# A change to a kernel

A Trainium2 kernel in Tile. Each change is traced through the code before it is run; then its result is given, and at the end why.

## The inputs

From the reference program:

~~~python
D_MODEL = 1024
BATCH = 1
SEQ = 128
DEPTH = 2
DEC_BATCH = 1
DEC_SEQ = 256
PAST_LEN = 128
GRID_W = 64
N_MOD = 9
FFN_DIM = 2816
EPS = 1e-6
GLA_HEADS = 4
GLA_DK = 64
GLA_DV = 128
GLA_GATE_RANK = 16
GLA_TAU = 16.0
GLA_CHUNK = 64
FN_GROUPS = 4
FN_CH = 128
SWA_HEADS = 16
SWA_KV_HEADS = 4
SWA_GROUP = SWA_HEADS // SWA_KV_HEADS
SWA_HD = 64
WINDOW = 128
ATTN_BLOCK = 128
ROPE_BASE = 10000.0
GLA_QK = GLA_HEADS * GLA_DK
GLA_V = GLA_HEADS * GLA_DV
FN_W = FN_GROUPS * FN_CH
L0_SPLITS = (GLA_QK, 2 * GLA_QK, 2 * GLA_QK + GLA_V, 2 * GLA_QK + 2 * GLA_V,
             2 * GLA_QK + 2 * GLA_V + GLA_GATE_RANK, 2 * GLA_QK + 2 * GLA_V + 2 * GLA_GATE_RANK)
L0_IN_DIM = L0_SPLITS[-1] + FN_W
L0_MIX = GLA_V + FN_W
SWA_Q = SWA_HEADS * SWA_HD
SWA_KV = SWA_KV_HEADS * SWA_HD
L1_IN_DIM = SWA_Q + 2 * SWA_KV
kernel_name = "hybrid_diffusion_gla_fnet_swa_step"
_drawn_inputs = setup_inputs
def setup_inputs(seed: int = 0) -> dict:
    key = jax.random.key(seed)
    ks = jax.random.split(key, 32)
    D = D_MODEL
    n = lambda k, shape, s: jax.random.normal(k, shape, jnp.float32) * s
    return {
        "x_prompt": n(ks[0], (BATCH, SEQ, D), 1.0),
        "x_sample": n(ks[1], (DEC_BATCH, DEC_SEQ, D), 1.0),
        "state_l0_gla_fwd": n(ks[2], (DEC_BATCH, GLA_HEADS, GLA_DK, GLA_DV), 0.3),
        "state_l0_gla_bwd": n(ks[3], (DEC_BATCH, GLA_HEADS, GLA_DK, GLA_DV), 0.3),
        "cache_l1_k": n(ks[4], (DEC_BATCH, PAST_LEN, SWA_KV_HEADS, SWA_HD), 1.0),
        "cache_l1_v": n(ks[5], (DEC_BATCH, PAST_LEN, SWA_KV_HEADS, SWA_HD), 1.0),
        "c": n(ks[6], (DEC_BATCH, D), 1.0),
        "c_ctx": n(ks[7], (D,), 1.0),
        "mod_w": n(ks[8], (DEPTH, D, N_MOD * D), 0.5 * D ** -0.5),
        "mod_b": n(ks[9], (DEPTH, N_MOD * D), 0.02),
        "norm_g": 1.0 + n(ks[10], (DEPTH, 3, D), 0.05),
        "ffn_w1": n(ks[11], (DEPTH, 2, D, FFN_DIM), D ** -0.5),
        "ffn_w3": n(ks[12], (DEPTH, 2, D, FFN_DIM), D ** -0.5),
        "ffn_w2": n(ks[13], (DEPTH, 2, FFN_DIM, D), FFN_DIM ** -0.5),
        "l0_w_in": n(ks[14], (D, L0_IN_DIM), D ** -0.5),
        "l0_w_gf": n(ks[15], (GLA_GATE_RANK, GLA_QK), GLA_GATE_RANK ** -0.5),
        "l0_b_gf": n(ks[16], (GLA_QK,), 0.1),
        "l0_w_gb": n(ks[17], (GLA_GATE_RANK, GLA_QK), GLA_GATE_RANK ** -0.5),
        "l0_b_gb": n(ks[18], (GLA_QK,), 0.1),
        "l0_g_head": 1.0 + n(ks[19], (GLA_DV,), 0.05),
        "l0_w_out": n(ks[20], (L0_MIX, D), L0_MIX ** -0.5),
        "l1_w_in": n(ks[21], (D, L1_IN_DIM), D ** -0.5),
        "l1_sink": n(ks[22], (SWA_KV_HEADS, SWA_GROUP), 0.5),
        "l1_w_out": n(ks[23], (SWA_Q, D), SWA_Q ** -0.5),
        "final_g": 1.0 + n(ks[24], (D,), 0.05),
    }
def setup_inputs(seed=0):
    import zlib
    import numpy as np
    out = dict(_drawn_inputs(seed))
    spreads = {}
    factors = {'state_l0_gla_fwd': 8.0,
     'state_l0_gla_bwd': 8.0,
     'cache_l1_k': 3.722,
     'cache_l1_v': 2.997,
     'l0_g_head': 8.0,
     'l1_sink': 47.719}
    for name, (base, spread) in spreads.items():
        noise = np.random.default_rng([zlib.crc32(name.encode()), seed]).standard_normal(out[name].shape)
        drawn = base * np.exp(spread * noise) if base else spread * noise
        out[name] = __import__('jax').numpy.asarray(drawn.astype(out[name].dtype))
    for name, factor in factors.items():
        out[name] = (out[name] * factor).astype(out[name].dtype)
    return out
~~~

## The kernel

This version passes the check below. Parts that the changes do not touch are left out, as marked.

~~~python
from contextlib import ExitStack
import numpy as np
import concourse.bass as bass
import concourse.tile as tile
from concourse import mybir
from concourse._compat import with_exitstack
F32 = mybir.dt.float32
F32R = mybir.dt.float32r
BF16 = mybir.dt.bfloat16
AF = mybir.ActivationFunctionType
ALU = mybir.AluOpType
AX = mybir.AxisListType
PSUM = bass.MemoryType.PSUM
P = 128
D = 1024
KD = D // P
TP, TS = 128, 256
T = TP + TS
FF = 2816
NFT = FF // P
NMOD = 9
EPS = 1e-6
TAU = 16.0
HD = 64
GROUPS = ((0, 0, TP), (1, TP, T))
TM = T + 2
TX = T + 4
TH = T + 16
MORE = {1: 2, 2: 3}
TURN = {3: 2, 5: 3}
LAG = 3
MOD_PACE = ((2, 0), (34, 42), (38, 42), (45, 48), (50, 48), (112, 120), (123, 120), (150, 128))
PSC = 0.125
NP_COLS = dict(modb=(0, 144), ng=(144, 192), fg=(192, 200), cc=(200, 216), bg=(216, 220), gh=(220, 221), sink=(221, 237))
NPAR = 237
@with_exitstack
def trunk(ctx, tc, a):
    nc = tc.nc
    act, dve, pool, pe = nc.scalar, nc.vector, nc.gpsimd, nc.tensor
    const = ctx.enter_context(tc.tile_pool(name="const", bufs=1))
    res = ctx.enter_context(tc.tile_pool(name="res", bufs=1))
    wts = ctx.enter_context(tc.tile_pool(name="wts", bufs=2))
    tmp = ctx.enter_context(tc.tile_pool(name="tmp", bufs=2))
    pso = ctx.enter_context(tc.tile_pool(name="pso", bufs=2, space=PSUM))
    psp = ctx.enter_context(tc.tile_pool(name="psp", bufs=3, space=PSUM))
    def one_bank(name):
        return pso.tile([P, 512], F32, tag="one", name=name)
    def two_banks(name):
        return psp.tile([P, 2, 512], F32, tag="two", name=name)
    def f(ap):
        return ap.bitcast(F32)
# ... lines 52 to 54 left out
    def after(ins, dep, reason="activation table runs"):
        tc.add_manual_dep(
            ins, dep.name,
            mybir.DependencyInfo(mybir.DependencyClass.NoSync, mybir.DependencyReason.DATA),
            reason=reason,
        )
    def actf(out, in_, func, kind, **kw):
        if table["set"] != kind:
            load = act.preload_act_table_set(sets[kind]).ins
            for dep in table["run"]:
                after(load, dep)
            table.update(set=kind, load=load, run=[])
        i = act.activation(out, in_, func, **kw)
        after(i.ins, table["load"])
        table["run"].append(i.ins)
        return i
    par = const.tile([P, NPAR], F32, name="par")
    nc.scalar.dma_start(par, a["params"])
    ident = const.tile([P, P], F32, name="ident")
    nc.scalar.dma_start(ident, a["ident"])
    x = res.tile([P, KD, T], F32, name="x")
    hh = res.tile([P, KD, TH], F32R, name="hh")
    hl = res.tile([P, KD, T], F32R, name="hl")
    def pcol(key):
        lo, hi = NP_COLS[key]
        return par[:, lo:hi]
    ones = const.tile([P, P], F32, name="ones")
    dve.memset(ones, 1.0 / D)
    ones_h = const.tile([P, P], F32, name="ones_h")
    dve.memset(ones_h, 1.0 / (P * 64))
    eps = const.tile([P, 1], F32, name="eps")
    dve.memset(eps, EPS)
    one = const.tile([P, 1], F32, name="one")
    dve.memset(one, 1.0)
    cs = const.tile([P, KD, 32], F32, name="cs")
    dve.memset(cs, 0.0)
    actf(cs[:, :, 0:2], pcol("cc").rearrange("p (c k) -> p k c", c=2), AF.Silu, "silu")
    mods = [[const.tile([P, KD, 2], F32, name=f"mods{l}_{v}") for v in range(NMOD)] for l in range(2)]
    def mod_fix(l, v, d0, d1):
        m = mods[l][v][:, d0:d1]
        if v % 3 == 1:
            g = pcol("ng")[:, (l * 3 + v // 3) * KD + d0 : (l * 3 + v // 3) * KD + d1]
            dve.scalar_tensor_tensor(
                m, m, 1.0, g.unsqueeze(2).broadcast_to([P, d1 - d0, 2]), op0=ALU.add, op1=ALU.mult
            )
        elif v in (2, 8):
            dve.tensor_scalar(m, m, 0.5, None, op0=ALU.mult)
    ready = {(0, 0), (0, 1)}
    def mod_bias(l, v):
        mb = pcol("modb")[:, (l * NMOD + v) * KD : (l * NMOD + v + 1) * KD]
        dve.tensor_tensor(mods[l][v], mods[l][v], mb.unsqueeze(2).broadcast_to([P, KD, 2]), op=ALU.add)
        mod_fix(l, v, 0, KD)
        ready.add((l, v))
    at = {"load": 0, "split": 0, "take": 0}
    cb = const.tile([P, 2, D], F32, name="cb")
    junk = const.tile([P, D], F32, name="junk")
    def mod_dots():
        for n in range(2, 2 * NMOD):
            l, v = divmod(n, NMOD)
            for d in range(KD):
                raw = wts.tile([P, D], F32, tag="modw", name=f"modw{l}_{v}_{d}", bufs=3)
# ... lines 116 to 126 left out
    done = [0]
    def pump():
        want = np.interp(at["take"], *zip(*MOD_PACE))
        while done[0] < want:
            next(dots)
            done[0] += 1
    def need(l, v):
        while (l, v) not in ready:
            next(dots)
            done[0] += 1
        return mods[l][v]
    def rsqrt(mean, n, name):
        lnv = tmp.tile([P, n], F32, tag="rs1", name=f"lnv_{name}", bufs=1)
        actf(lnv, mean, AF.Ln, "exp", bias=eps)
        r0 = tmp.tile([P, n], F32, tag="rs2", name=f"r0_{name}")
        by_act = actf(r0, lnv, AF.Exp, "exp", scale=-0.5).ins
        u = tmp.tile([P, n], F32, tag="rs3", name=f"u_{name}", bufs=1)
        dve.scalar_tensor_tensor(u, mean, EPS, r0, op0=ALU.add, op1=ALU.mult)
        dve.scalar_tensor_tensor(u, u, -0.5, r0, op0=ALU.mult, op1=ALU.mult)
        by_dve = dve.scalar_tensor_tensor(r0, u, 1.5, r0, op0=ALU.add, op1=ALU.mult).ins
        pace["rsqrt"] = (by_act, by_dve)
        return r0
    class Norm:
        def __init__(self, name):
            self.name, self.n = name, 0
            self.ssq = res.tile([P, T], F32, tag="ssq", name=f"ssq_{name}")
        def add(self, d):
            if self.n == 0:
                act.activation(self.ssq, x[:, d], AF.Square)
            else:
                sq = tmp.tile([P, T], F32, tag="sq", name=f"sq_{self.name}_{d}")
                act.activation(sq, x[:, d], AF.Square)
                pool.tensor_tensor(self.ssq, self.ssq, sq, op=ALU.add)
            self.n += 1
        def finish(self):
            mean = one_bank(f"mean_{self.name}")[:, :T]
            pe.matmul(mean, lhsT=ones, rhs=self.ssq, start=True, stop=True)
            self.r = rsqrt(mean, T, self.name)
    def split(hi, lo, src, behind=None):
        i = act.copy(hi, src).ins
        pace["last"] = dve.tensor_tensor(lo, src, f(hi), op=ALU.subtract).ins
        if behind:
            after(i, behind[0], "the norm before later weights")
            after(pace["last"], behind[1], "the norm before later weights")
    class Feed(Norm):
        def __init__(self, l, n):
            super().__init__(f"n{l}{n}")
            self.l, self.i = l, 3 * n
        def shifts(self, d0, d1):
            b = need(self.l, self.i)[:, d0:d1]
            need(self.l, self.i + 1)
            split(hh[:, d0:d1, T:TM], hh[:, d0:d1, TM:TX], b)
        def feed(self, d):
            sc = mods[self.l][self.i + 1][:, d]
            for c, t0, t1 in GROUPS:
                act.mul(hh[:, d, t0:t1], x[:, d, t0:t1], sc[:, c : c + 1])
                dve.scalar_tensor_tensor(
                    hl[:, d, t0:t1], x[:, d, t0:t1], sc[:, c : c + 1], f(hh[:, d, t0:t1]), op0=ALU.mult, op1=ALU.subtract
                )
    class Last(Norm):
        def __init__(self):
            super().__init__("final")
            self.rest, self.means = [], []
        def add(self, d):
            if d < KD - 1:
                super().add(d)
                return
            sq = tmp.tile([P, T], F32, tag="sq", name=f"sq_final_{d}")
            for c, t0, t1 in GROUPS:
                act.activation(sq[:, t0:t1], x[:, d, t0:t1], AF.Square)
            self.rest.append(sq)
        def feed(self, d):
            g = pcol("fg")[:, d : d + 1]
            if d < KD - 1:
                act.mul(x[:, d], x[:, d], g)
            else:
                dve.tensor_scalar(x[:, d], x[:, d], g, None, op0=ALU.mult)
        def finish(self):
            terms = [self.ssq] + self.rest
            for c, t0, t1 in GROUPS:
                mean = one_bank(f"mean_final{c}")[:, : t1 - t0]
                for n, t in enumerate(terms):
                    i = pe.matmul(mean, lhsT=ones, rhs=t[:, t0:t1], start=(n == 0), stop=(n == len(terms) - 1))
                    after(i.ins, pace["product"], "the last products before the means")
                self.means.append(mean)
        def put(self, c, t0, t1, pieces):
            r = rsqrt(self.means[c], t1 - t0, f"final{c}")
            for n, (d0, d1) in enumerate(pieces):
                xs = x[:, d0:d1, t0:t1]
                dve.tensor_tensor(xs, xs, r.unsqueeze(1).broadcast_to([P, d1 - d0, t1 - t0]), op=ALU.mult)
                (nc.sync, nc.scalar)[n % 2].dma_start(a["yT"][:, d0:d1, t0:t1], xs)
    stream = []
    def plan():
        def out(w, nk, key):
            i = 0
            for s in range(4):
                for k0 in range(0, nk, KD):
                    n = min(KD, nk - k0)
                    stream.append(((key, s, k0), w[:, i * 256 : (i + n) * 256], 256))
                    i += n
        def cols(src, key):
            stream.append((key, src, P))
        for l in range(2):
# ... lines 230 to 247 left out
    def load_to(n):
        while at["load"] < min(n, len(stream)):
            i = at["load"]
            src = stream[i][1]
            raws[i] = wts.tile([P, src.shape[-1]], F32, tag="raw", name=f"raw{i}", bufs=3)
            nc.sync.dma_start(raws[i], src)
            at["load"] += 1
    def split_to(n):
        while at["split"] < min(n, len(stream)):
# ... lines 257 to 261 left out
            for h in range(0, w, 1024):
                e = min(1024, w - h)
                hi = wts.tile([P, e], F32R, tag="whi", name=f"whi{i}_{h}", bufs=4)
                lo = wts.tile([P, e], F32R, tag="wlo", name=f"wlo{i}_{h}", bufs=4)
                split(hi, lo, raw[:, h : h + e], pace["rsqrt"] if i == 3 else None)
                parts_of[i].append((hi.rearrange("p (k m) -> p k m", m=m), lo.rearrange("p (k m) -> p k m", m=m)))
            at["split"] += 1
    def take(key, ahead=True):
        i = at["take"]
        assert stream[i][0] == key, (stream[i][0], key)
        if ahead:
            split_to(i + 2)
            load_to(i + 4)
        at["take"] += 1
        return parts_of.pop(i)
    def mm3(out, wh, wl, mh, ml, start, stop):
        first = pe.matmul(out, lhsT=wh, rhs=mh, start=start, stop=False)
        pe.matmul(out, lhsT=wh, rhs=ml, start=False, stop=False)
        pace["product"] = pe.matmul(out, lhsT=wl, rhs=mh, start=False, stop=stop).ins
        return first
    def mm3x(out, wh, wl, k):
        first = pe.matmul(out[:, :TX], lhsT=wh, rhs=hh[:, k, :TX], start=(k == 0), stop=False)
        pe.matmul(out[:, :T], lhsT=wh, rhs=hl[:, k], start=False, stop=False)
        pe.matmul(out[:, :TM], lhsT=wl, rhs=hh[:, k, :TM], start=False, stop=(k == KD - 1))
        return first
    def products(pp, u, by_tile=False):
        for m, k in [(m, k) for k in range(KD) for m in range(2)] if by_tile else [(m, k) for m in range(2) for k in range(KD)]:
            wh, wl = u[m]
            mm3x(pp[:, m], wh[:, k], wl[:, k], k)
    def shifted(pp, name):
        wb = tmp.tile([P, 2, 2], F32, tag="wb", name=f"{name}_wb")
        dve.reduce_sum(wb, pp[:, :, T:TX].rearrange("p a (h c) -> p a c h", h=2), axis=AX.X)
        return wb
    def spread(dst, pp, feed, name):
        wb = shifted(pp, name)
        dve.tensor_tensor(dst, pp[:, :, :T], feed.r.unsqueeze(1).broadcast_to([P, 2, T]), op=ALU.mult)
        for c, t0, t1 in GROUPS:
            dve.tensor_tensor(
                dst[:, :, t0:t1], dst[:, :, t0:t1], wb[:, :, c : c + 1].broadcast_to([P, 2, t1 - t0]), op=ALU.add
            )
    def project(key, feed, dst, name, pp=None):
        u = take(key)
        pp = two_banks(name) if pp is None else pp
        products(pp, u)
        spread(dst, pp, feed, name)
        pump()
    def project_out(nk, parts, l, v, nxt, name, shared=False, order=None):
        gate = need(l, v)
        def finish(acc, s, m):
            d = 2 * s + m
            for c, t0, t1 in GROUPS:
                dve.scalar_tensor_tensor(
                    x[:, d, t0:t1], acc[:, m, t0:t1], gate[:, d, c : c + 1], x[:, d, t0:t1], op0=ALU.mult, op1=ALU.add
                )
            nxt.add(d)
            if not shared:
                nxt.feed(d)
        for s in range(4):
            acc = two_banks(f"{name}_acc{s}")
            for k0 in range(0, nk, KD):
                n = min(KD, nk - k0)
                u = take((name, s, k0))
                ks = sorted(range(n), key=order.index) if order and s < 3 else range(n)
                end = k0 + n == nk
                apart = isinstance(nxt, Last) and s == 3 and end
                for m, k in [(m, k) for m in range(2) for k in ks] if apart else [(m, k) for k in ks for m in range(2)]:
                    mh, ml = parts(k0 + k)
                    wh, wl = u[k // 4]
                    cols = slice(m * P, m * P + P)
                    last = end and k == ks[-1]
                    mm3(acc[:, m, :T], wh[:, k % 4, cols], wl[:, k % 4, cols], mh, ml, k0 == 0 and k == ks[0], last)
                    if apart and last:
                        finish(acc, s, m)
                pump()
            if not apart:
                for m in range(2):
                    finish(acc, s, m)
        if shared:
            for d in range(KD):
                nxt.feed(d)
    def ffn(l, fi, feed, make_next, begun=()):
        name = f"ffn{l}{fi}"
        with tc.tile_pool(name=f"g_{name}", bufs=1) as gp:
            gh = gp.tile([P, NFT, T], F32R, name=f"gh_{name}")
            gl = gp.tile([P, NFT, T], F32R, name=f"gl_{name}")
            def combine(ft, pp):
                e = tmp.tile([P, 2, T], F32, tag="ev", name=f"{name}_e{ft}")
                dve.tensor_tensor(e, pp[:, :, :T], feed.r.unsqueeze(1).broadcast_to([P, 2, T]), op=ALU.mult)
                wb = shifted(pp, f"{name}{ft}")
                for c, t0, t1 in GROUPS:
                    actf(e[:, 0, t0:t1], e[:, 0, t0:t1], AF.Silu, "silu", bias=wb[:, 0, c : c + 1])
                    dve.scalar_tensor_tensor(
                        e[:, 1, t0:t1], e[:, 1, t0:t1], wb[:, 1, c : c + 1], e[:, 0, t0:t1], op0=ALU.add, op1=ALU.mult
                    )
                split(gh[:, ft], gl[:, ft], e[:, 1])
            waiting = []
            for ft in range(NFT):
                if ft < len(begun):
                    pp = begun[ft]
                else:
                    u = take(("w13", l, fi, ft))
                    pp = two_banks(f"{name}_p{ft}")
                    products(pp, u, ft == 0)
                waiting.append((ft, pp))
                if ft == 0:
                    continue
# ... lines 368 to 377 left out
    def next_feed(l, n):
        def make():
            feed = Feed(l, n)
            feed.shifts(0, KD)
            return feed
        return make
    def mixer_gla_fnet(l, feed, make_next):
        with tc.tile_pool(name="mix0", bufs=1) as mp, tc.tile_pool(name="mix0w", bufs=2) as mw:
            cst = {}
            for key, shape in (("cs_p", [P, 2, P]), ("cs_s", [P, 2, 2, P]), ("cc", [P, 256]), ("mask", [P, 256]),
                               ("rmask", [P, T]), ("wg", [32, 2, 256]), ("s0f", [P, 2, P]), ("s0b", [P, 2, P])):
                cst[key] = mp.tile(shape, F32, name=f"c_{key}")
                nc.scalar.dma_start(cst[key], a[key])
            gh8 = mp.tile([P, 1], F32, name="gh8")
            dve.tensor_scalar(gh8, pcol("gh"), PSC, None, op0=ALU.mult)
            qk = mp.tile([P, 2, 2, T], F32, tag="qk", name="qk")
# ... lines 394 to 401 left out
            lr = mp.tile([32, T], F32, name="lr")
            dve.tensor_tensor(lr, pl[:32, :T], feed.r[:32], op=ALU.mult)
            for c, t0, t1 in GROUPS:
                dve.tensor_scalar(
                    lr[:, t0:t1], lr[:, t0:t1], pl[:32, T + c : T + c + 1], pl[:32, TM + c : TM + c + 1], op0=ALU.add, op1=ALU.add
                )
            spread(qk[:, 0], pp, feed, "in0_0")
            pump()
            project(("in0", 1), feed, qk[:, 1], "in0_1")
            qd, ki, dec = {}, {}, {}
            kt = mp.tile([P, 3, 2, 2, P], F32, name="kt")
            ke = {}
            for dr in range(2):
                for pr in range(2):
                    nm = f"{dr}{pr}"
                    z = one_bank(f"z{nm}")[:, :T]
                    pe.matmul(z, lhsT=cst["wg"][:, dr, pr * P : pr * P + P], rhs=lr, start=True, stop=True)
                    bias = pcol("bg")[:, 2 * dr + pr : 2 * dr + pr + 1]
                    az = tmp.tile([P, T], F32, tag="sq", name=f"az{nm}")
                    act.activation(az, z, AF.Abs, bias=bias)
                    mz = tmp.tile([P, T], F32, tag="rs2", name=f"mz{nm}")
                    dve.tensor_scalar(mz, z, bias, 0.0, op0=ALU.add, op1=ALU.min)
                    actf(az, az, AF.Exp, "exp", scale=-1.0)
                    actf(az, az, AF.Ln, "exp", bias=one)
                    dve.tensor_tensor(mz, mz, az, op=ALU.subtract)
                    b = tmp.tile([P, T], F32, tag="sq", name=f"b{nm}")
                    rv = slice(None, None, -1) if dr else slice(None)
                    dve.tensor_tensor_scan(b[:, rv], cst["rmask"], mz[:, rv], 0.0, op0=ALU.mult, op1=ALU.add)
                    b6 = b.rearrange("p (c t) -> p c t", c=6)
                    bl = b6[:, :, 0:1] if dr else b6[:, :, 63:64]
                    df = mw.tile([P, T], F32, tag="ke", name=f"df{nm}")
                    pool.tensor_tensor(df.rearrange("p (c t) -> p c t", c=6), bl.broadcast_to([P, 6, 64]), b6, op=ALU.subtract)
                    qd[dr, pr] = mp.tile([P, T], F32, name=f"qd{nm}")
                    actf(qd[dr, pr], b, AF.Exp, "exp", scale=1.0 / TAU)
                    e6 = qd[dr, pr].rearrange("p (c t) -> p c t", c=6)
                    dec[dr, pr] = mp.tile([P, 6], F32, name=f"dec{nm}")
                    dve.tensor_copy(dec[dr, pr], e6[:, :, 0] if dr else e6[:, :, 63])
                    dve.tensor_tensor(qd[dr, pr], qk[:, 0, pr], qd[dr, pr], op=ALU.mult)
                    ki[dr, pr] = mp.tile([P, T], F32, name=f"ki{nm}")
                    actf(ki[dr, pr], b, AF.Exp, "exp", scale=-1.0 / TAU)
                    dve.tensor_tensor(ki[dr, pr], qk[:, 1, pr], ki[dr, pr], op=ALU.mult)
                    actf(df, df, AF.Exp, "exp", scale=1.0 / TAU)
                    pool.tensor_tensor(df, qk[:, 1, pr], df, op=ALU.mult)
                    ke[dr, pr] = df
            def turn_keys(dr):
                for pr in range(2):
                    pt = one_bank(f"ket{dr}{pr}")[:, :T]
                    for t in range(3):
                        pe.transpose(pt[:, t * P : t * P + P], ke[dr, pr][:, t * P : t * P + P], ident)
                    act.copy(kt[:, :, dr, pr], pt.rearrange("p (t k) -> p t k", t=3))
            v = mp.tile([P, 3, 512], F32, name="v0")
            def turn_values(i, vt):
                pf = two_banks(f"vt{i}").rearrange("p a b -> p (a b)")
                for t in range(3):
                    for m in range(2):
                        o = (2 * t + m) * P
                        pe.transpose(pf[:, o : o + P], vt[:, m, t * P : t * P + P], ident)
                act.copy(v[:, :, i * 256 : i * 256 + 256], pf[:, :768].rearrange("p (t m) -> p t m", t=3))
            sg = mp.tile([P, 4, T], F32, name="sg")
            for i in range(2):
                project(("og", i), feed, sg[:, 2 * i : 2 * i + 2], f"og{i}")
                actf(sg[:, 2 * i : 2 * i + 2], sg[:, 2 * i : 2 * i + 2], AF.Silu, "silu")
            uu, vts = [], []
            for i in range(2):
                vts.append(tmp.tile([P, 2, T], F32, tag="ev", name=f"vT{i}"))
                project(("v0", i), feed, vts[i], f"v0_{i}")
                turn_keys(i)
            def channels(i):
                uu.append(tmp.tile([P, 2, T], F32, tag="ev", name=f"u{i}"))
                project(("u0", i), feed, uu[i], f"u0_{i}")
            st = mp.tile([P, 6, 2, P], F32, tag="qk", name="states")
            s_in = {(0, 2): cst["s0f"], (1, 5): cst["s0b"]}
            def advance(c, dr, to):
                t, hf = c // 2, c % 2
                pd = one_bank(f"delta{c}{dr}")
                rows = slice(64 * hf, 64 * hf + 64)
                for pr in range(2):
                    for par_ in range(2):
                        hd = 2 * pr + par_
                        pe.matmul(
                            pd[64 * par_ : 64 * par_ + 64, pr * P : pr * P + P],
                            lhsT=kt[rows, t, dr, pr, 64 * par_ : 64 * par_ + 64],
                            rhs=v[rows, t, hd * P : hd * P + P], start=True, stop=True,
                        )
                if to is None or c in (0, 1):
                    s = mp.tile([P, 2, P], F32, name=f"s{c}{dr}")
                else:
                    s = st[:, 3 * dr + (c - 2) % 3]
                prev = s_in.get((dr, c))
                for pr in range(2):
                    cols = slice(pr * P, pr * P + P)
                    if prev is None:
                        dve.tensor_copy(s[:, pr], pd[:, cols])
                    else:
                        dve.scalar_tensor_tensor(
                            s[:, pr], prev[:, pr], dec[dr, pr][:, c : c + 1], pd[:, cols], op0=ALU.mult, op1=ALU.add
                        )
                if to is not None:
                    s_in[dr, to] = s
                return s
            fh = mp.tile([P, 2, T], F32R, name="fh")
            fl = mp.tile([P, 2, T], F32R, name="fl")
            def outputs(k):
                return (fh[:, k - 4], fl[:, k - 4]) if k in (4, 5) else (hh[:, k, :T], hl[:, k, :T])
            def fourier(g):
                pa = two_banks(f"fa{g}").rearrange("p a b -> p (a b)")
                for t in range(3):
                    pe.matmul(pa[:, t * 256 : t * 256 + 256], lhsT=uu[g // 2][:, g % 2, t * P : t * P + P], rhs=cst["cc"], start=True, stop=True)
                y = mw.tile([P, 3, 256], F32, tag="fy", name=f"fy{g}", bufs=1)
                act.copy(y[:, :2].rearrange("p t c -> p (t c)"), pa[:, :512])
                dve.tensor_tensor(y[:, 2], y[:, 1], pa[:, 512:768], op=ALU.subtract)
                dve.tensor_tensor(y[:, 1], y[:, 1], pa[:, 512:768], op=ALU.add)
                pb = one_bank(f"fb{g}")[:, :T]
                for part, (o, tab) in enumerate(((0, cst["cs_p"]), (P, cst["cs_s"][:, 0]), (2 * P, cst["cs_s"][:, 1]))):
                    for i in range(2):
                        pe.matmul(pb[:, o : o + P], lhsT=y[:, part, i * P : i * P + P], rhs=tab[:, i], start=(i == 0), stop=(i == 1))
                oh, ol = outputs(4 + g)
                act.copy(oh[:, :P], pb[:, :P])
                act.copy(oh[:, P:].rearrange("p (t e) -> p e t", e=2), pb[:, P:].rearrange("p (e t) -> p e t", e=2))
                dve.tensor_tensor(ol[:, :P], pb[:, :P], f(oh[:, :P]), op=ALU.subtract)
                dve.tensor_tensor(
                    ol[:, P:].rearrange("p (t e) -> p e t", e=2), pb[:, P:].rearrange("p (e t) -> p e t", e=2),
                    f(oh[:, P:]).rearrange("p (t e) -> p e t", e=2), op=ALU.subtract,
                )
            def scores(t):
                ts = slice(t * P, t * P + P)
                pa = two_banks(f"at{t}")
                for pr in range(2):
                    for dr in range(2):
                        i = 2 * pr + dr
                        for par_ in range(2):
                            rows = slice(64 * par_, 64 * par_ + 64)
                            pe.matmul(pa[:, par_, i * P : i * P + P], lhsT=ki[dr, pr][rows, ts], rhs=qd[dr, pr][rows, ts], start=True, stop=True)
                pa = pa.rearrange("p a (r d x) -> p (a r) d x", r=2, d=2)
                mk = [cst["mask"][:, d * P : d * P + P].unsqueeze(1).broadcast_to([P, 4, P]) for d in range(2)]
                w = tmp.tile([P, 4, P], F32, tag="rs1", name=f"am{t}", bufs=1)
                dve.tensor_tensor(w, pa[:, :, 0], mk[0], op=ALU.mult)
                w2 = mw.tile([P, 4, P], F32, tag="as", name=f"as{t}")
                dve.tensor_tensor(w2, pa[:, :, 1], mk[1], op=ALU.mult)
                pool.tensor_tensor(w2, w2, w, op=ALU.add)
                return w2
            def attend(t, am):
                ts = slice(t * P, t * P + P)
                po = two_banks(f"o{t}")
                sq = tmp.tile([P, 2, 256], F32, tag="rs3", name=f"osq{t}", bufs=1)
                todo = [(dr, c) for c in (2 * t, 2 * t + 1) for dr in range(2) if (dr, c) in s_in]
                for pr in range(2):
                    for par_ in range(2):
                        hd = 2 * pr + par_
                        pe.matmul(po[:, par_, pr * P : pr * P + P], lhsT=v[:, t, hd * P : hd * P + P], rhs=am[:, 2 * par_ + pr],
                                  start=True, stop=not todo, skip_group_check=True)
                    for n_, (dr, c) in enumerate(todo):
                        o0 = pr * P + (c % 2) * 64
                        for par_ in range(2):
                            rows = slice(64 * par_, 64 * par_ + 64)
                            pe.matmul(po[:, par_, o0 : o0 + 64], lhsT=s_in[dr, c][rows, pr], rhs=qd[dr, pr][rows, c * 64 : c * 64 + 64],
                                      start=False, stop=(n_ == len(todo) - 1), skip_group_check=True)
                act.activation(sq, po[:, :, :256], AF.Square)
                pm = one_bank(f"om{t}")
                pe.matmul(pm, lhsT=ones_h, rhs=sq.rearrange("p a t -> p (a t)"), start=True, stop=True)
                r = rsqrt(pm, 512, f"o{t}")
                r2 = r.rearrange("p (a t) -> p a t", a=2)
                dve.tensor_tensor(r2, po[:, :, :256], r2, op=ALU.mult)
                r4 = r.rearrange("p (h t) -> p h t", h=4)
                dve.scalar_tensor_tensor(r4, r4, gh8, sg[:, :, ts], op0=ALU.mult, op1=ALU.mult)
                split(hh[:, :4, ts], hl[:, :4, ts], r4)
            def deltas():
                for i in range(3):
                    advance(2 + i, 0, 3 + i)
                    advance(5 - i, 1, 4 - i)
                    if i == 0:
                        advance(0, 0, 1)
                        advance(1, 1, 0)
                    if i == 1:
                        nc.sync.dma_start(a["sf"], advance(1, 0, None))
                        nc.sync.dma_start(a["sb"], advance(0, 1, None))
            turn_values(0, vts[0])
            channels(0)
            turn_values(1, vts[1])
            deltas()
            am = [scores(0), scores(1)]
            fourier(0)
            fourier(1)
            channels(1)
            attend(0, am[0])
            am.append(scores(2))
            attend(1, am[1])
            fourier(2)
            attend(2, am[2])
            fourier(3)
            nxt = make_next()
            project_out(KD, outputs, l, 5, nxt, "out0", True, [4, 5, 6, 7, 0, 1, 2, 3])
        return nxt
    def mixer_swa(l, feed, make_next):
        with tc.tile_pool(name="mix1", bufs=1) as mp, tc.tile_pool(name="mix1w", bufs=2) as mw:
            cst = {}
            for key, shape, dt in (("rot", [P, P], F32), ("rope", [P, 2, TS], F32), ("band", [P, 2, P], BF16), ("identb", [P, P], BF16)):
                cst[key] = mp.tile(shape, dt, name=f"c_{key}")
                nc.scalar.dma_start(cst[key], a[key])
            kc = mp.tile([P, 2, T], F32, name="kc")
            vc = mp.tile([P, 256], F32, name="vc")
# ... lines 603 to 606 left out
            nsink = mp.tile([P, 16], F32, name="nsink")
            dve.tensor_scalar(nsink, pcol("sink"), -1.0, None, op0=ALU.mult)
            def rope(src, dst, nm):
                pr = one_bank(f"rot{nm}").rearrange("p (m t) -> p m t", m=2)
                for m in range(2):
                    pe.matmul(pr[:, m], lhsT=cst["rot"], rhs=src[:, m], start=True, stop=True)
                t2 = mw.tile([P, 2, TS], F32, tag="rp2", name=f"rp2{nm}")
                dve.tensor_tensor(t2, pr, cst["rope"][:, 1:2].broadcast_to([P, 2, TS]), op=ALU.mult)
                pool.tensor_tensor(dst, src, cst["rope"][:, 0:1].broadcast_to([P, 2, TS]), op=ALU.mult)
                pool.tensor_tensor(dst, dst, t2, op=ALU.add)
# ... lines 617 to 623 left out
            kr = mp.tile([P, 2, T], F32, name="kr")
# ... lines 625 to 627 left out
            vt = mp.tile([P, 3, 256], F32, name="v1")
            vT = tmp.tile([P, 2, T], F32, tag="ev", name="vT1")
            spread(vT, pq, feed, "in1_v")
            pump()
            qs = mp.tile([P, 8, T], F32, name="qs")
            def queries(i, pp=None):
                project(("in1", i), feed, qs[:, 2 * i : 2 * i + 2], f"in1_q{i}", pp)
            def turn(i):
                q2 = qs[:, 2 * i : 2 * i + 2, P:]
                rope(q2, q2, f"q{i}")
# ... lines 638 to 651 left out
            def score_banks():
                turns[0] += 1
                return banks[turns[0] % 2]
# ... lines 655 to 671 left out
            def probs(kp, blk, g, s):
                nm = f"{kp}{blk}{g}"
                if blk == 0:
                    n, j0, bufs = 4, 4 * kp, 1
                    tile_ = mw.tile([P, 2, 4, P], F32, tag="pw0", name=f"pw{nm}", bufs=1)
                    s, w = s.rearrange("p a (g k) -> p g a k", g=4), tile_.rearrange("p a g k -> p g a k")
                else:
                    n, j0, bufs = 1, 4 * kp + g, LAG + 2
                    tile_ = mw.tile([P, 2, T], F32, tag="pw", name=f"pw{nm}", bufs=LAG + 2)
                    s, w = s[:, :, :T].unsqueeze(1), tile_.unsqueeze(1)
                sink = nsink[:, 2 * j0 : 2 * (j0 + n)]
                mx = mw.tile([P, 2 * n], F32, tag=f"mx{n}", name=f"mx{nm}", bufs=bufs)
                dve.reduce_max(mx.rearrange("p (g a) -> p g a", g=n), s, axis=AX.X)
                dve.scalar_tensor_tensor(mx, mx, -PSC, sink, op0=ALU.mult, op1=ALU.min)
                es = mw.tile([P, 2 * n], F32, tag=f"es{n}", name=f"es{nm}", bufs=bufs)
                last = dve.tensor_tensor(es, mx, sink, op=ALU.subtract).ins
                sm = mw.tile([P, 2 * n], F32, tag=f"sm{n}", name=f"sm{nm}", bufs=bufs)
# ... lines 689 to 695 left out
                return tile_
            def scale(behind=None):
                w, sm, es, n = unscaled.pop(0)
                i = dve.tensor_tensor(sm, sm, es, op=ALU.add)
                if behind:
                    after(i.ins, behind, "the next block's maxima before the sums")
                dve.reciprocal(sm, sm)
                for i in range(2 * n):
                    g, par_ = divmod(i, 2)
                    e = pool if par_ else dve
                    e.tensor_scalar(w[:, g, par_], w[:, g, par_], sm[:, i : i + 1], None, op0=ALU.mult)
            def turn_probs(kp, blk, g, w):
                nm = f"{kp}{blk}{g}"
                pt = banks[2]
                w = w.rearrange("p a g k -> p a (g k)") if blk == 0 else w
                n = 512 if blk == 0 else T
                for par_ in range(2):
                    for i in range(n // P):
                        pe.transpose(pt[:, par_, i * P : i * P + P], w[:, par_, i * P : i * P + P], ident)
                wt = mw.tile([P, 2, n], F32, tag="pT0" if blk == 0 else "pT", name=f"pT{nm}", bufs=1 if blk == 0 else 2)
                act.copy(wt, pt[:, :, :n])
                return wt
            outs = {}
            def attend(kp, blk, g, wt):
                ts = slice(blk * P, blk * P + P)
                if (kp, blk) not in outs:
                    outs[kp, blk] = one_bank(f"av{kp}{blk}")
                po = outs[kp, blk]
                if blk == 0:
                    for par_, rows in enumerate(halves):
                        c0 = (2 * kp + par_) * 64
                        pe.matmul(po[rows], lhsT=vt[:, 0, c0 : c0 + 64], rhs=wt[:, par_], start=True, stop=True, skip_group_check=True)
                else:
                    for i, vv in enumerate((vc, vt[:, 1], vt[:, 2])):
                        for par_, rows in enumerate(halves):
                            c0 = (2 * kp + par_) * 64
                            pe.matmul(po[rows, g * P : g * P + P], lhsT=vv[:, c0 : c0 + 64], rhs=wt[:, par_, i * P : i * P + P],
                                      start=(i == 0), stop=(i == 2), skip_group_check=True)
                if g == 3:
                    split(hh[:, kp * 4 : kp * 4 + 4, ts], hl[:, kp * 4 : kp * 4 + 4, ts], po.rearrange("p (g t) -> p g t", g=4))
# ... lines 736 to 759 left out
    feed, begun = Feed(0, 0), []
    with tc.tile_pool(name="boot", bufs=1) as bp, tc.manual_schedule(engines={mybir.EngineType.PE}):
        raw_mod, rows = {}, {}
        def load(q):
            nc.sync.dma_start(x[:, 2 * q : 2 * q + 2], a["xT"][:, 2 * q : 2 * q + 2])
            for half in range(2):
                raw_mod[q, half] = bp.tile([P, 4, 512], F32, name=f"raw_mod0_{q}{half}")
                nc.sync.dma_start(raw_mod[q, half], a["modw0"][q, half].rearrange("p (k c) -> p k c", k=4))
# ... lines 768 to 773 left out
        def begin(ft, *ks):
            if ft == len(begun):
                units.append(take(("w13", 0, 0, ft), False))
                begun.append(two_banks(f"ffn00_p{ft}"))
            for k in ks:
                for i in range(2):
                    wh, wl = units[ft][i]
                    mm3x(begun[ft][:, i], wh[:, k], wl[:, k], k)
        def sums(q):
            acc = one_bank(f"mod0_{q}")[:, :P]
            for half in range(2):
                for k in range(4):
                    for j in range(4):
                        pe.matmul(
                            acc[32 * j : 32 * j + 32, :], lhsT=cs[:, 4 * half + k, :], rhs=raw_mod[q, half][:, k, j * P : j * P + P],
                            start=(half == 0 and k == 0), stop=(half == 1 and k == 3), tile_position=(0, 32 * j),
                        )
            rows[q] = bp.tile([P, P], F32, name=f"modrow0_{q}")
            dve.tensor_copy(rows[q], acc)
# ... lines 793 to 831 left out
    feed = ffn(0, 0, feed, next_feed(0, 1), begun)
    feed = mixer_gla_fnet(0, feed, next_feed(0, 2))
    feed = ffn(0, 1, feed, next_feed(1, 0))
    feed = ffn(1, 0, feed, next_feed(1, 1))
    feed = mixer_swa(1, feed, next_feed(1, 2))
# ... lines 837 to 840 left out
_OUTS = {
    "yT": (P, KD, T), "sf": (P, 2, P), "sb": (P, 2, P), "k_out": (2, P, P), "v_out": (P, 256),
}
def _tiles(w):
    k, n = w.shape
    return w.reshape(k // P, P, n).transpose(1, 0, 2)
def _col(v):
    return v.reshape(-1, P).T
def _out_w(w):
    k = w.shape[0] // P
    return w.reshape(k, P, 4, 256).transpose(1, 2, 0, 3).reshape(P, 4 * k * 256)
def _constants():
# ... lines 853 to 856 left out
    same = (s[:, None] // 64) == (s[None, :] // 64)
# ... lines 858 to 861 left out
    def dft(n):
        k = (np.arange(n)[:, None] * np.arange(n)[None, :]) % n
        ang = 2.0 * np.pi * k / n
        return np.cos(ang), np.sin(ang)
# ... lines 866 to 878 left out
    row = np.repeat(np.arange(TS // 64), 64).astype(np.float32)
# ... lines 880 to 882 left out
    cos, sin = np.tile(np.cos(ang).T, (2, 1)), np.tile(np.sin(ang).T, (2, 1))
# ... lines 884 to 889 left out
def _layout(i):
# ... lines 891 to 897 left out
    mw = i["mod_w"].reshape(2, KD, P, NMOD, D).transpose(0, 3, 1, 2, 4).reshape(2 * NMOD, KD, P, D)
# ... lines 899 to 903 left out
    o["w2"] = np.stack([np.stack([_out_w(i["ffn_w2"][l, n]) for n in range(2)]) for l in range(2)])
    def cols(w, lo, n):
        return w[:, lo : lo + n].reshape(KD, P, n // P, P).transpose(1, 2, 0, 3).reshape(P, KD * n)
    w = i["l0_w_in"]
# ... lines 908 to 929 left out
def kernel(**inputs):
# ... lines 931 to 936 left out
    aps = {
        k: nc.dram_tensor(f"in_{k}", v.shape, mybir.dt.from_np(v.dtype), kind="ExternalInput").ap()
        for k, v in arrays.items()
    }
    for k, shape in _OUTS.items():
        aps[k] = nc.dram_tensor(f"out_{k}", shape, F32, kind="ExternalOutput").ap()
# ... lines 943 to 946 left out
    st = [r[k].transpose(1, 0, 2).reshape(1, 4, 64, P) for k in ("out_sf", "out_sb")]
# ... lines 948 to 955 left out
~~~

## The check

Each version is built for the chip and then run in the instruction-level simulator with its race detector on. The run must end, and the outputs must be finite and agree with the reference within bounds. A version can fail by a data race, a semaphore race, a deadlock, NaN or inf, wrong values, a read of memory that it has not written, or a refusal by the build. The simulator fills memory that was never written with NaN and refuses most reads of bytes that still belong to an earlier tile. Tile gives a tile its slot at its first write; tiles of one tag take their slots in the order in which the code first writes them, while other ready work may be reordered; a deadlock over slots is found when the kernel is built.

## Change 1, to the kernel above

~~~diff
--- before.py
+++ after.py
@@ -288,6 +288,10 @@
         for m, k in [(m, k) for k in range(KD) for m in range(2)] if by_tile else [(m, k) for m in range(2) for k in range(KD)]:
             wh, wl = u[m]
             mm3x(pp[:, m], wh[:, k], wl[:, k], k)
+    def half(pp, u, m):
+        wh, wl = u[m]
+        for k in range(KD):
+            mm3x(pp[:, m], wh[:, k], wl[:, k], k)
     def shifted(pp, name):
         wb = tmp.tile([P, 2, 2], F32, tag="wb", name=f"{name}_wb")
         dve.reduce_sum(wb, pp[:, :, T:TX].rearrange("p a (h c) -> p a c h", h=2), axis=AX.X)
@@ -412,6 +416,7 @@
             kt = mp.tile([P, 3, 2, 2, P], F32, name="kt")
             ke = {}
             for dr in range(2):
+                kes = mw.tile([P, 2, T], F32, tag="fy", name=f"df{dr}")
                 for pr in range(2):
                     nm = f"{dr}{pr}"
                     z = one_bank(f"z{nm}")[:, :T]
@@ -429,7 +434,7 @@
                     dve.tensor_tensor_scan(b[:, rv], cst["rmask"], mz[:, rv], 0.0, op0=ALU.mult, op1=ALU.add)
                     b6 = b.rearrange("p (c t) -> p c t", c=6)
                     bl = b6[:, :, 0:1] if dr else b6[:, :, 63:64]
-                    df = mw.tile([P, T], F32, tag="ke", name=f"df{nm}")
+                    df = kes[:, pr]
                     pool.tensor_tensor(df.rearrange("p (c t) -> p c t", c=6), bl.broadcast_to([P, 6, 64]), b6, op=ALU.subtract)
                     qd[dr, pr] = mp.tile([P, T], F32, name=f"qd{nm}")
                     actf(qd[dr, pr], b, AF.Exp, "exp", scale=1.0 / TAU)
@@ -466,51 +471,70 @@
                 vts.append(tmp.tile([P, 2, T], F32, tag="ev", name=f"vT{i}"))
                 project(("v0", i), feed, vts[i], f"v0_{i}")
                 turn_keys(i)
-            def channels(i):
+            def channels(i, between):
                 uu.append(tmp.tile([P, 2, T], F32, tag="ev", name=f"u{i}"))
-                project(("u0", i), feed, uu[i], f"u0_{i}")
+                u = take(("u0", i))
+                pp = two_banks(f"u0_{i}")
+                half(pp, u, 0)
+                between()
+                half(pp, u, 1)
+                spread(uu[i], pp, feed, f"u0_{i}")
+                pump()
             st = mp.tile([P, 6, 2, P], F32, tag="qk", name="states")
             s_in = {(0, 2): cst["s0f"], (1, 5): cst["s0b"]}
-            def advance(c, dr, to):
-                t, hf = c // 2, c % 2
-                pd = one_bank(f"delta{c}{dr}")
-                rows = slice(64 * hf, 64 * hf + 64)
-                for pr in range(2):
-                    for par_ in range(2):
-                        hd = 2 * pr + par_
-                        pe.matmul(
-                            pd[64 * par_ : 64 * par_ + 64, pr * P : pr * P + P],
-                            lhsT=kt[rows, t, dr, pr, 64 * par_ : 64 * par_ + 64],
-                            rhs=v[rows, t, hd * P : hd * P + P], start=True, stop=True,
-                        )
-                if to is None or c in (0, 1):
-                    s = mp.tile([P, 2, P], F32, name=f"s{c}{dr}")
-                else:
-                    s = st[:, 3 * dr + (c - 2) % 3]
-                prev = s_in.get((dr, c))
-                for pr in range(2):
-                    cols = slice(pr * P, pr * P + P)
-                    if prev is None:
-                        dve.tensor_copy(s[:, pr], pd[:, cols])
+            steps = ((2, 0, 3), (5, 1, 4), (0, 0, 1), (1, 1, 0), (4, 0, 5), (3, 1, 2), (0, 1, None), (1, 0, None), (4, 1, 3), (3, 0, 4))
+            chain = ((2, 0), (5, 1), (0, 0), (1, 1), (3, 0), (4, 1), (1, 0), (0, 1), (4, 0), (3, 1))
+            def deltas():
+                banks = [b[:, i] for b in (two_banks("delta0"), two_banks("delta1")) for i in range(2)] + [one_bank("delta2"), one_bank("delta3")]
+                pds, to_of = {}, {}
+                for n, (c, dr, to) in enumerate(steps):
+                    cols = slice(n % 4 // 2 * 256, n % 4 // 2 * 256 + 256)
+                    pds[c, dr], to_of[c, dr] = banks[n // 4 * 2 + n % 2][:, cols], to
+                for n in range(0, len(steps), 2):
+                    for pr in range(2):
+                        for par_ in range(2):
+                            for c, dr, to in steps[n : n + 2]:
+                                t, hf = c // 2, c % 2
+                                rows = slice(64 * hf, 64 * hf + 64)
+                                hd = 2 * pr + par_
+                                pe.matmul(
+                                    pds[c, dr][64 * par_ : 64 * par_ + 64, pr * P : pr * P + P],
+                                    lhsT=kt[rows, t, dr, pr, 64 * par_ : 64 * par_ + 64],
+                                    rhs=v[rows, t, hd * P : hd * P + P], start=True, stop=True, skip_group_check=True,
+                                )
+                for c, dr in chain:
+                    to = to_of[c, dr]
+                    if to is None or c in (0, 1):
+                        s = mp.tile([P, 2, P], F32, name=f"s{c}{dr}")
                     else:
-                        dve.scalar_tensor_tensor(
-                            s[:, pr], prev[:, pr], dec[dr, pr][:, c : c + 1], pd[:, cols], op0=ALU.mult, op1=ALU.add
-                        )
-                if to is not None:
-                    s_in[dr, to] = s
-                return s
+                        s = st[:, 3 * dr + (c - 2) % 3]
+                    prev = s_in.get((dr, c))
+                    for pr in range(2):
+                        cols = slice(pr * P, pr * P + P)
+                        if prev is None:
+                            dve.tensor_copy(s[:, pr], pds[c, dr][:, cols])
+                        else:
+                            dve.scalar_tensor_tensor(
+                                s[:, pr], prev[:, pr], dec[dr, pr][:, c : c + 1], pds[c, dr][:, cols], op0=ALU.mult, op1=ALU.add
+                            )
+                    if to is not None:
+                        s_in[dr, to] = s
+                    else:
+                        nc.sync.dma_start(a["sb" if dr else "sf"], s)
             fh = mp.tile([P, 2, T], F32R, name="fh")
             fl = mp.tile([P, 2, T], F32R, name="fl")
             def outputs(k):
                 return (fh[:, k - 4], fl[:, k - 4]) if k in (4, 5) else (hh[:, k, :T], hl[:, k, :T])
-            def fourier(g):
+            def by_channel(g):
                 pa = two_banks(f"fa{g}").rearrange("p a b -> p (a b)")
                 for t in range(3):
                     pe.matmul(pa[:, t * 256 : t * 256 + 256], lhsT=uu[g // 2][:, g % 2, t * P : t * P + P], rhs=cst["cc"], start=True, stop=True)
-                y = mw.tile([P, 3, 256], F32, tag="fy", name=f"fy{g}", bufs=1)
+                y = mw.tile([P, 2, T], F32, tag="fy", name=f"fy{g}").rearrange("p a b -> p (a b)").rearrange("p (t c) -> p t c", t=3)
                 act.copy(y[:, :2].rearrange("p t c -> p (t c)"), pa[:, :512])
                 dve.tensor_tensor(y[:, 2], y[:, 1], pa[:, 512:768], op=ALU.subtract)
                 dve.tensor_tensor(y[:, 1], y[:, 1], pa[:, 512:768], op=ALU.add)
+                return y
+            def by_token(g, y):
                 pb = one_bank(f"fb{g}")[:, :T]
                 for part, (o, tab) in enumerate(((0, cst["cs_p"]), (P, cst["cs_s"][:, 0]), (2 * P, cst["cs_s"][:, 1]))):
                     for i in range(2):
@@ -536,27 +560,32 @@
                 mk = [cst["mask"][:, d * P : d * P + P].unsqueeze(1).broadcast_to([P, 4, P]) for d in range(2)]
                 w = tmp.tile([P, 4, P], F32, tag="rs1", name=f"am{t}", bufs=1)
                 dve.tensor_tensor(w, pa[:, :, 0], mk[0], op=ALU.mult)
-                w2 = mw.tile([P, 4, P], F32, tag="as", name=f"as{t}")
+                if t < 2:
+                    w2 = mw.tile([P, 4, P], F32, tag="as", name=f"as{t}")
+                else:
+                    w2 = tmp.tile([P, 4, P], F32, tag="rs2", name=f"as{t}")
                 dve.tensor_tensor(w2, pa[:, :, 1], mk[1], op=ALU.mult)
                 pool.tensor_tensor(w2, w2, w, op=ALU.add)
                 return w2
-            def attend(t, am):
-                ts = slice(t * P, t * P + P)
-                po = two_banks(f"o{t}")
-                sq = tmp.tile([P, 2, 256], F32, tag="rs3", name=f"osq{t}", bufs=1)
+            def attend(t, am, po):
                 todo = [(dr, c) for c in (2 * t, 2 * t + 1) for dr in range(2) if (dr, c) in s_in]
                 for pr in range(2):
                     for par_ in range(2):
                         hd = 2 * pr + par_
                         pe.matmul(po[:, par_, pr * P : pr * P + P], lhsT=v[:, t, hd * P : hd * P + P], rhs=am[:, 2 * par_ + pr],
-                                  start=True, stop=not todo, skip_group_check=True)
+                                  start=True, stop=False, skip_group_check=True)
                     for n_, (dr, c) in enumerate(todo):
                         o0 = pr * P + (c % 2) * 64
                         for par_ in range(2):
                             rows = slice(64 * par_, 64 * par_ + 64)
                             pe.matmul(po[:, par_, o0 : o0 + 64], lhsT=s_in[dr, c][rows, pr], rhs=qd[dr, pr][rows, c * 64 : c * 64 + 64],
                                       start=False, stop=(n_ == len(todo) - 1), skip_group_check=True)
+            def squares(t, po):
+                sq = tmp.tile([P, 2, 256], F32, tag="rs3", name=f"osq{t}", bufs=1)
                 act.activation(sq, po[:, :, :256], AF.Square)
+                return sq
+            def gated(t, po, sq):
+                ts = slice(t * P, t * P + P)
                 pm = one_bank(f"om{t}")
                 pe.matmul(pm, lhsT=ones_h, rhs=sq.rearrange("p a t -> p (a t)"), start=True, stop=True)
                 r = rsqrt(pm, 512, f"o{t}")
@@ -565,30 +594,31 @@
                 r4 = r.rearrange("p (h t) -> p h t", h=4)
                 dve.scalar_tensor_tensor(r4, r4, gh8, sg[:, :, ts], op0=ALU.mult, op1=ALU.mult)
                 split(hh[:, :4, ts], hl[:, :4, ts], r4)
-            def deltas():
-                for i in range(3):
-                    advance(2 + i, 0, 3 + i)
-                    advance(5 - i, 1, 4 - i)
-                    if i == 0:
-                        advance(0, 0, 1)
-                        advance(1, 1, 0)
-                    if i == 1:
-                        nc.sync.dma_start(a["sf"], advance(1, 0, None))
-                        nc.sync.dma_start(a["sb"], advance(0, 1, None))
-            turn_values(0, vts[0])
-            channels(0)
-            turn_values(1, vts[1])
-            deltas()
-            am = [scores(0), scores(1)]
-            fourier(0)
-            fourier(1)
-            channels(1)
-            attend(0, am[0])
-            am.append(scores(2))
-            attend(1, am[1])
-            fourier(2)
-            attend(2, am[2])
-            fourier(3)
+            y, am, po = {}, {}, {}
+            with tc.manual_schedule(engines={mybir.EngineType.PE}):
+                turn_values(0, vts[0])
+                channels(0, lambda: turn_values(1, vts[1]))
+                am[0] = scores(0)
+                channels(1, deltas)
+                am[1] = scores(1)
+                am[2] = scores(2)
+                for g in range(2):
+                    y[g] = by_channel(g)
+                pair = two_banks("o01")
+                po[0], po[1] = pair[:, :, :256], pair[:, :, 256:]
+                for t in range(2):
+                    attend(t, am[t], po[t])
+                po[2] = two_banks("o2")[:, :, :256]
+                attend(2, am[2], po[2])
+                for g in range(2):
+                    by_token(g, y[g])
+                gated(0, po[0], squares(0, po[0]))
+                gated(1, po[1], squares(1, po[1]))
+                for g in range(2, 4):
+                    y[g] = by_channel(g)
+                gated(2, po[2], squares(2, po[2]))
+                for g in range(2, 4):
+                    by_token(g, y[g])
             nxt = make_next()
             project_out(KD, outputs, l, 5, nxt, "out0", True, [4, 5, 6, 7, 0, 1, 2, 3])
         return nxt
~~~

### Trace

1. The diff, hunk by hunk.
- `half(pp, u, m)`: one 8-step accumulation into bank `m` of a two-bank tile.
- `kes`: `[P, 2, T]` in `mw`, tag `fy`. `df` becomes `kes[:, pr]`, and tag `ke` goes.
- `channels(i, between)`: calls `between()` between its two halves.
- `advance` becomes `steps`, `chain` and a `deltas()` that packs ten results into six PSUM banks.
- `fourier` splits into `by_channel` and `by_token`; `y` uses tag `fy` with two buffers.
- `scores(2)` puts `w2` in `tmp` tag `rs2`.
- `attend` splits into `attend`, `squares` and `gated`, and tokens 0 and 1 share tile `pair`.
- The driver block runs under `manual_schedule` for PE.

2. SBUF space. Before, `ke` was 2 × 1536 B and `fy` 1 × 3072 B, 6144 B together. Now `fy` is 2 × 2·384·4 = 6144 B. `rs2` was already sized by `rsqrt(pm, 512, ...)`, 2048 B, and `as2` is 4·128·4 = 2048 B. There is no growth.

3. Does `fy` rotate safely? First writes come as df0, df1, y0, y1, y2, y3. y0 needs df0 free; its last readers are the transposes of `turn_keys(0)`, issued before the manual block. y1 needs df1, read by `turn_keys(1)`, also earlier. y2 and y3 follow `by_token(0)` and `by_token(1)`, which stand earlier in PE order. The view 768 → `(t c)` with t=3 gives 256 columns. Every read column is written: `y[:, :2]` by ACT, `y[:, 2]` by DVE.

4. Does `half` keep its accumulation? `mm3x` starts at k=0 and stops at k=7 in `pp[:, m]`. Half 0 is complete before `between()`, and half 1 starts later in the other bank. `between` writes only other tiles. The weights `u` stay held meanwhile, but `between` calls no `take`, so the four `whi`/`wlo` slots see the old demand.

5. `deltas` banks, with n → (chunk, dr), row half, bank, columns.
- n=0 (2,0): half 0, bank 0, columns 0. n=1 (5,1): half 1, bank 1, columns 0.
- n=2 (0,0): half 0, bank 0, columns 256. n=3 (1,1): half 1, bank 1, columns 256.
- n=4 (4,0) and n=6 (0,1): half 0, bank 2. n=5 (3,1) and n=7 (1,0): half 1, bank 3.
- n=8 (4,1): half 0, bank 4. n=9 (3,0): half 1, bank 5.
The Trainium skill's PSUM page says that writes from different row tiles into one bank and quadrant collide. The interleaved pair therefore matters. Each even bank receives only rows 0–63 and each odd bank only rows 64–127, so no bank mixes row tiles.

6. Does a `start=True` destroy a neighbour in the shared bank? The same page says it clears bits, not data. Each delta is one matmul with start and stop, so nothing later adds onto it. All values survive.

7. Is `chain` in dependency order? (3,0) reads `s_in[0,3]` from (2,0). (4,1) reads `s_in[1,4]` from (5,1). (1,0) reads `s_in[0,1]` from (0,0), and (0,1) reads `s_in[1,0]` from (1,1). (4,0) reads `s_in[0,4]` from (3,0), whose `to` is 4, and (3,1) reads `s_in[1,3]` from (4,1), whose `to` is 3. This is the order of the old calls. State slots are 0,1,2 for forward chunks 2,3,4 and 3,5,4 for backward 5,4,3, all distinct. `dr`=0, c=1 goes to `sf` and `dr`=1, c=0 to `sb`, as before. The update has one PSUM tensor input, `pds`, and writes SBUF: legal for VectorE.

8. Are all states present at `attend`? `channels(1, deltas)` is traced before any attend. For t=0 `todo` is [(1,0), (0,1)]; for t=1 it has four entries, (0,2), (1,2), (0,3), (1,3); for t=2 four more, with (0,4), (1,4), (0,5), (1,5). `todo` is never empty, so changing `stop=not todo` to `stop=False` alters nothing.

9. Can sharing `pair` break an accumulation? `attend(0)` does pr=0 start, adds, pr=1 start, adds, in banks `par_`. The pr=1 start clears bits of finished pr=0 columns only. `attend(1)` then starts in columns 256–511 after every add of `attend(0)`, an order that `manual_schedule` on PE fixes. The clear cannot meet an open sum. Columns `[:, :, :256]` and `[:, :, 256:]` are disjoint.

10. Can ACT or DVE meet PE, or each other, in `pair`'s banks? `squares(0)` is traced after `attend(1)`, and both name one tile, so the bank-level dependency tracker orders them. It also orders DVE's `r2` product of `gated(0)` against ACT's `squares(1)`.

11. PSUM slots for `two` (3): vt0, u0_0, vt1, at0, u0_1, delta0, delta1, at1, at2, fa0, fa1, o01, o2, fa2, fa3. The tightest point is u0_1, delta0 and delta1 together with delta2 and delta3: 6 + 2 = 8 banks. Does delta1 wait on something behind it on PE? It needs at0 released by the two mask products, whose inputs precede it. at1 needs u0_1 (read by `spread` after half 1, earlier on PE) or delta0 (chain, all matmuls earlier). o01 and o2 leave one slot, and fa2 takes it after fa0 and fa1 are copied out. fa3 can reuse that slot once y2 is formed. No wait points forward.

12. Slots for `one` (2): delta2, delta3, fb0, fb1, om0, om1, om2, fb2, fb3. Each is read by DVE or ACT without a later PE instruction. fb0 needs the slot of delta2 or delta3, so chain step (4,1) or (3,0), each of which depends only on finished matmuls.

13. `rs2` (2 slots) also holds `feed.r`. The order is feed.r, the four mz tiles, as2, r0_o0, r0_o1, r0_o2. as2 takes the mz slot. r0_o0 needs feed.r free, whose last reader is `spread(uu[1], ...)` inside `channels(1)`, earlier. r0_o1 needs as2 free, and `attend(2)` comes before `gated(1)`. The doubt closes there.

14. `rs3` (1): osq0, u_o0, osq1, u_o1, osq2, u_o2. Each `gated` evaluates its own `squares` just before it, so osq1 does not sit in front of u_o0. `rs1` alternates am0, am1, am2, lnv_o0 and on, each released by its pool add or Exp. `as` has two tiles in two slots. `ev`: u0's first write follows `turn_values(0)`, and u1's follows `turn_values(1)` inside `channels(0)`.

15. `hh` overwrites: `by_token(2)`, `by_token(3)` and `split(hh[:, :4, ts], ...)` come after both u0 products, the last readers of the old `hh`. `mod_dots` is partly left out, but `pump()` is called as often and at the same `take` counts.

16. Forecast. No fault is found. The riskiest new access is `attend(1)` starting groups in the banks that hold token block 0's sums; the manual PE order around `attend(t, am[t], po[t])` closes it. What remains is builder behaviour over mixing automatic and manual PE order. The version is expected to pass.

Verdict before the run: it passes the check (chance of passing: 88 in 100).

### Result

The version passed the check. It also gave the right result on a Trainium2 chip.

## Why change 1 passed

A near version failed with a data race:

~~~text
PsumBankConflict: PSUM bank conflict (core 0): PE WRITE(delta0_3539) and the earlier PE WRITE(delta0_3539) both use PSUM bank 2, partitions 0-31, and nothing orders them: the earlier instruction is PE instruction #2139 and engine PE is only synchronized with PE instructions through #2106. PSUM collision: two Tensor Engine matmuls from different row tiles (stationary operands at SBUF partitions 0 and 64, tiling mode 64x64) write the same PSUM bank quadrant (partitions 0-63 and 0-63) without ordering. The PE array runs different row tiles of one tiling mode concurrently; on trn2 this is NRT error 1004 (PSUM_COLLISION) at 4 or more fp32 columns per matmul and silently wrong sums at 1-2 columns. [cut]
~~~

From that version to this one:

~~~diff
--- before.py
+++ after.py
@@ -483,11 +483,12 @@
             st = mp.tile([P, 6, 2, P], F32, tag="qk", name="states")
             s_in = {(0, 2): cst["s0f"], (1, 5): cst["s0b"]}
-            steps = ((2, 0, 3), (5, 1, 4), (0, 0, 1), (1, 1, 0), (4, 0, 5), (3, 1, 2), (1, 0, None), (0, 1, None), (3, 0, 4), (4, 1, 3))
+            steps = ((2, 0, 3), (5, 1, 4), (0, 0, 1), (1, 1, 0), (4, 0, 5), (3, 1, 2), (0, 1, None), (1, 0, None), (4, 1, 3), (3, 0, 4))
             chain = ((2, 0), (5, 1), (0, 0), (1, 1), (3, 0), (4, 1), (1, 0), (0, 1), (4, 0), (3, 1))
             def deltas():
-                banks = [two_banks("delta0"), two_banks("delta1"), one_bank("delta2").unsqueeze(1)]
+                banks = [b[:, i] for b in (two_banks("delta0"), two_banks("delta1")) for i in range(2)] + [one_bank("delta2"), one_bank("delta3")]
                 pds, to_of = {}, {}
                 for n, (c, dr, to) in enumerate(steps):
-                    pds[c, dr], to_of[c, dr] = banks[n // 4][:, n % 4 // 2, n % 2 * 256 : n % 2 * 256 + 256], to
+                    cols = slice(n % 4 // 2 * 256, n % 4 // 2 * 256 + 256)
+                    pds[c, dr], to_of[c, dr] = banks[n // 4 * 2 + n % 2][:, cols], to
                 for n in range(0, len(steps), 2):
                     for pr in range(2):
@@ -568,4 +569,5 @@
                 return w2
             def attend(t, am, po):
+                todo = [(dr, c) for c in (2 * t, 2 * t + 1) for dr in range(2) if (dr, c) in s_in]
                 for pr in range(2):
                     for par_ in range(2):
@@ -573,6 +575,4 @@
                         pe.matmul(po[:, par_, pr * P : pr * P + P], lhsT=v[:, t, hd * P : hd * P + P], rhs=am[:, 2 * par_ + pr],
                                   start=True, stop=False, skip_group_check=True)
-                todo = [(dr, c) for c in (2 * t, 2 * t + 1) for dr in range(2) if (dr, c) in s_in]
-                for pr in range(2):
                     for n_, (dr, c) in enumerate(todo):
                         o0 = pr * P + (c % 2) * 64
~~~

The change could most easily have broken in `deltas()`, where each inner trip issues matmuls for two chunks with stationary rows at partitions 0 and 64. The PSUM skill page gives the rule: two matmuls from different row tiles may not write one bank and quadrant at the same time, and tensor queue order does not prevent it. The line `banks[n // 4 * 2 + n % 2][:, cols]` separates them by the parity of `n`. The reordered `steps` gives every even `n` a chunk with `hf` 0 and every odd `n` one with `hf` 1, so no bank receives both.

The near version used `banks[n // 4][:, n % 4 // 2, ...]`. Its (2, 0) and (5, 1) both landed in the first bank of `delta0`, in different columns. The message shows this kind of clash: two `delta0` writes in bank 2, stationary operands at 0 and 64. Which pair it met is not named; the first is likely.

The old `advance` took one bank per call and wrote one row half into it.

The near version also issued both `pr` starts before any state term in `attend`. The second start clears the bits of the first's columns, so a later term would overwrite them. That fault is not run. The restored nesting avoids it.

The trace in hindsight. The forecast was right. Step 5 decided it: its ten chunk, half and bank assignments recount correctly, and it names the row-tile rule. Step 9 closes the other PSUM risk, a start that clears an open sum. Step 6 is false in "Each delta is one matmul with start and stop": each delta is four matmuls, two `pr` by two `par_`, each with its own start and stop. They write disjoint columns or partitions, so its conclusion stands. Step 16 left builder behaviour over manual PE order open, and step 15 leaned on the partly omitted `mod_dots`; for this version the simulator result and the chip's right result settle both.

To carry over. When small matmuls are packed into shared PSUM banks, list for each one the stationary start partition, the tiling mode and the bank, and check that no bank and quadrant takes two row tiles of one tiling mode without a wait or an explicit drain. Where groups accumulate in one bank and quadrant, check too that no start falls between another group's start and its last added term.
